# A change to a kernel

A Trainium2 kernel in raw Bass. Each change is traced through the code before it is run; then its result is given, and at the end why.

## The inputs

From the reference program:

~~~python
D_MODEL = 1024
BATCH = 1
SEQ = 256
DEPTH = 2
N_META = 16
D_MIX = D_MODEL
POOL_WIDTH = D_MIX // 4
POOL_WINDOWS = (2, 4, 8, 16)
POOL_GROUP = POOL_WIDTH // len(POOL_WINDOWS)
CONV_WIDTH = D_MIX // 4
CONV_K = 3
GLA_WIDTH = D_MIX // 2
GLA_HEADS = 4
GLA_DV = GLA_WIDTH // GLA_HEADS
GLA_DK = GLA_DV // 2
GLA_KW = GLA_HEADS * GLA_DK
GLA_GATE_RANK = 16
GLA_TAU = 16.0
GLA_CHUNK = 64
D_FF = 2816
FFN_RESID = 0.5
EPS = 1e-6
PROJ_SIZES = (POOL_WIDTH, CONV_WIDTH, CONV_WIDTH, CONV_WIDTH, GLA_KW, GLA_KW, GLA_WIDTH, GLA_GATE_RANK, GLA_WIDTH)
D_PROJ = sum(PROJ_SIZES)
kernel_name = 'hymba_pool_conv_gla_macaron_block'
_drawn_inputs = setup_inputs
def setup_inputs(seed: int = 0) -> dict:
    key = jax.random.key(seed)
    ks = jax.random.split(key, 22)
    f32 = jnp.float32
    nrm = lambda k, shape, s: jax.random.normal(k, shape, f32) * s
    gain = lambda k, shape: 1.0 + 0.02 * jax.random.normal(k, shape, f32)
    return {
        'x': nrm(ks[0], (BATCH, SEQ, D_MODEL), 1.0),
        'meta': nrm(ks[1], (N_META, D_MODEL), 1.0),
        'ffn1_pre': gain(ks[2], (DEPTH, D_MODEL)),
        'ffn1_post': gain(ks[3], (DEPTH, D_MODEL)),
        'ffn1_wg': nrm(ks[4], (DEPTH, D_MODEL, D_FF), D_MODEL ** -0.5),
        'ffn1_wu': nrm(ks[5], (DEPTH, D_MODEL, D_FF), D_MODEL ** -0.5),
        'ffn1_wd': nrm(ks[6], (DEPTH, D_FF, D_MODEL), D_FF ** -0.5),
        'mix_pre': gain(ks[7], (DEPTH, D_MODEL)),
        'mix_post': gain(ks[8], (DEPTH, D_MODEL)),
        'w_in': nrm(ks[9], (DEPTH, D_MODEL, D_PROJ), D_MODEL ** -0.5),
        'pool_w': nrm(ks[10], (DEPTH, len(POOL_WINDOWS), POOL_GROUP, POOL_GROUP), POOL_GROUP ** -0.5),
        'pool_scale': gain(ks[11], (DEPTH, POOL_WIDTH)),
        'conv_w': nrm(ks[12], (DEPTH, CONV_K, CONV_WIDTH), CONV_K ** -0.5),
        'gla_w2': nrm(ks[13], (DEPTH, GLA_GATE_RANK, GLA_KW), GLA_GATE_RANK ** -0.5),
        'gla_b2': nrm(ks[14], (DEPTH, GLA_KW), 0.01),
        'gla_norm': gain(ks[15], (DEPTH, GLA_WIDTH)),
        'w_out': nrm(ks[16], (DEPTH, D_MIX, D_MODEL), D_MIX ** -0.5),
        'ffn2_pre': gain(ks[17], (DEPTH, D_MODEL)),
        'ffn2_post': gain(ks[18], (DEPTH, D_MODEL)),
        'ffn2_wg': nrm(ks[19], (DEPTH, D_MODEL, D_FF), D_MODEL ** -0.5),
        'ffn2_wu': nrm(ks[20], (DEPTH, D_MODEL, D_FF), D_MODEL ** -0.5),
        'ffn2_wd': nrm(ks[21], (DEPTH, D_FF, D_MODEL), D_FF ** -0.5),
    }
def setup_inputs(seed=0):
    import zlib
    import numpy as np
    out = dict(_drawn_inputs(seed))
    spreads = {}
    factors = {'ffn1_post': 3.232,
     'mix_post': 2.691,
     'pool_scale': 12.181,
     'gla_b2': 8.0,
     'gla_norm': 13.593,
     'ffn2_pre': 4.072,
     'ffn2_post': 16.417}
    for name, (base, spread) in spreads.items():
        noise = np.random.default_rng([zlib.crc32(name.encode()), seed]).standard_normal(out[name].shape)
        drawn = base * np.exp(spread * noise) if base else spread * noise
        out[name] = __import__('jax').numpy.asarray(drawn.astype(out[name].dtype))
    for name, factor in factors.items():
        out[name] = (out[name] * factor).astype(out[name].dtype)
    return out
~~~

## The kernel

This version passes the check below. Parts that the changes do not touch are left out, as marked.

~~~python
from contextlib import ExitStack
import numpy as np
import concourse.bass as bass
from concourse import mybir
ALU = mybir.AluOpType
ACT = mybir.ActivationFunctionType
F32 = mybir.dt.float32
F32R = mybir.dt.float32r
I32 = mybir.dt.int32
U32 = mybir.dt.uint32
P = 128
NMETA = 16
D = 1024
KT = D // P
FF = 2816
FT = FF // P
GROUPS = FT // 2
HEADS = 4
EPS = 1e-6
RING = 4
UNIT = 2048
DOWN_K = (6, 6, 5, 5)
LOG_DECAY_MIN = -50.0
MIX_UNITS = 14
TAU = 16.0
WARM_START, WARM_BOUNDARY = 6, 3
C_QK = 1024
C_GLOW = 2048
PROJ = (("v0", 1536), ("v1", 1792), ("pool", 0), ("cb", 256), ("cc", 512), ("cu", 768), ("g0", 2064), ("g1", 2320))
OUT = {name: n + 1 for n, name in enumerate(("q", "k", "pool", "cb", "cc", "cu", "g0", "g1"))}
EVACS = len(OUT)
POOL_WINDOWS = (2, 4, 8, 16)
BASE = 4
LEVELS = (8, 16, 32)
MASKED = 1 + len(LEVELS)
TAILED = 3
JOBS = MASKED + 4
# ... lines 38 to 51 left out
def trunk(nc, x, meta, ffn1_pre, ffn1_post, ffn1_wg, ffn1_wu, ffn1_wd, mix_pre, mix_post, w_in,
          pool_w, pool_scale, conv_w, gla_w2, gla_b2, gla_norm, w_out,
          ffn2_pre, ffn2_post, ffn2_wg, ffn2_wu, ffn2_wd, consts, out):
    SEQ = x.shape[1]
    T = SEQ + NMETA
    DEPTH = w_in.shape[0]
    TAIL = T - 2 * P
    FFN_UNITS = 2 * GROUPS + 4 * len(DOWN_K)
    phases = []
    u0 = 0
    for layer in range(DEPTH):
        for kind in ("ffn1", "mix", "ffn2"):
# ... lines 64 to 71 left out
    NB = len(phases)
    def weights(ph):
        wg, wu, wd = (ffn1_wg, ffn1_wu, ffn1_wd) if ph["kind"] == "ffn1" else (ffn2_wg, ffn2_wu, ffn2_wd)
        tiled = lambda w: w[ph["layer"]].rearrange("(k p) n -> p k n", p=P)
        return tiled(wg), tiled(wu), tiled(wd)
    ctx = ExitStack()
    with ctx:
        def sb(name, shape, dt=F32):
            return ctx.enter_context(nc.sbuf_tensor(name, shape, dt))
        def sem(name):
            return ctx.enter_context(nc.semaphore(name))
# ... lines 83 to 102 left out
        sq_odd = sb("sq_odd", [P, 2, T])
        mean4 = sb("mean4", [P, T // 4])
        root4 = sb("root4", [P, T // 4])
        def mask(n, rows, cols):
            at = P + 2 * T + n * 32
            return cst[0:rows, at:at + cols].bitcast(U32)
        ffn_floats = 2 * FT * T + 8 * T
        PAD = 16
# ... lines 111 to 115 left out
        def place(name, shape, dt=F32):
            n = 4 * int(np.prod(shape[1:]))
            t = nc.alloc_sbuf_tensor_at(name, shape, dt, offset=arena_at + laid[0])
            laid[0] += n
            assert laid[0] <= arena_bytes, (name, laid[0], arena_bytes)
            return t
# ... lines 122 to 136 left out
        lt = place("lt", [P, 2, T])
        dec = place("dec", [P, 2, 2, T])
        qd = place("qd", [P, 2, 2, T])
        kd = place("kd", [P, 2, 2, T])
# ... lines 141 to 147 left out
        yq_lo = place("yq_lo", [P, 4, T], F32R)
        mid = place("mid", [P, 2, T // BASE])
        z_pad = place("z_pad", [P, 2, 2 + T])
        glow = z_pad[0:NMETA, 0, 2:2 + T]
        y_tmp = sq_odd
        inv_dec = lt
        c_b = lt
        y_head = v
        o_sq2 = kd
        sq_even = dec[:, 0]
        f_flat = f[:, :, :].rearrange("p k t -> p (k t)")
        n_win = 2 * (PAD + T)
        pool_in, win_a, win_b = (f_flat[:, i * n_win:(i + 1) * n_win].rearrange("p (a t) -> p a t", a=2)
                                 for i in range(3))
        ps = ctx.enter_context(nc.psum_tensor("ps", [P, 8, 512], F32))
        raw_in = [sem(f"raw_in{i}") for i in range(RING)]
        unit_hi = sem("unit_hi")
        unit_lo = sem("unit_lo")
        unit_used = sem("unit_used")
# ... lines 167 to 176 left out
        ones_set = sem("ones_set")
# ... lines 178 to 182 left out
        xl_ready = sem("xl_ready")
        sq_ready = sem("sq_ready")
        ss_pre = sem("ss_pre")
        pre_root = sem("pre_root")
        pre_inv = sem("pre_inv")
# ... lines 188 to 194 left out
        gate_ready = sem("gate_ready")
        silu_done = sem("silu_done")
        up_evac = sem("up_evac")
        hid_mul = sem("hid_mul")
        hid_hi_ready = sem("hid_hi_ready")
        hid_lo_ready = sem("hid_lo_ready")
        pair_out = sem("pair_out")
        sq_pair = sem("sq_pair")
        sq_used = sem("sq_used")
        ss_post = sem("ss_post")
        done_out = sem("done_out")
        m_evac = sem("m_evac")
        m_cleared = sem("m_cleared")
        half_done = sem("half_done")
        tile_done = sem("tile_done")
        z_mm = sem("z_mm")
        z_out = sem("z_out")
        lt_step = sem("lt_step")
        dec_arg = sem("dec_arg")
# ... lines 214 to 244 left out
        C = {}
# ... lines 246 to 254 left out
        def col(name, layer, i):
            base, per = C[name]
            c = base + layer * per + i
            return par[:, c:c + 1]
        def load_rows(eng, name, src, per, landed):
            r0 = C[name][0]
            if name == "conv_w":
                by_tile = src.rearrange("l j (a p) -> (l j a) p", p=P)
            else:
                by_tile = src.rearrange("l (a p) -> (l a) p", p=P)
            eng.dma_start(par_rows[r0:r0 + DEPTH * per, :], by_tile).then_inc(landed, 16)
        def f32(ap):
            return ap.bitcast(F32)
        def quarters(x_, t0):
            return x_[:, t0:T].rearrange("p (j t) -> p j t", j=4)
        def squares(blk, pair):
            if phases[blk]["kind"] == "mix":
                return sq_odd if pair % 2 else sq_even
            return sq_all[:, 2 * pair:2 * pair + 2]
        def spread(ph_t0, n):
            w = (T - ph_t0) // 4
            src = ps[:, 4:8, 0:w]
            return src if n == 1 else src.unsqueeze(1).to_broadcast([P, n, 4, w])
        def last_of(ph, what):
            return ph["u0"] + what + 1 + RING
        UP_UNITS = 2 * GROUPS
        def job_bank(j):
            return 4 + 2 * (j % 2)
        @block.sync
        def _(sp):
            def load(slot, value, *copies):
                sp.wait_ge(unit_lo, value)
                for dst, src in copies:
                    sp.dma_start(dst, src).then_inc(raw_in[slot], 16)
            def first_unit():
                wg, wu, _ = weights(phases[0])
                dst = raw[:, 0].rearrange("p (s k n) -> p s k n", s=2, k=4)
                sp.dma_start(meta_tok[:, :], meta).then_inc(x_in[0], 16)
                for half in range(2):
                    cols, ks = slice(half * 512, half * 512 + 512), slice(2 * half, 2 * half + 2)
                    for tt in range(2):
                        sp.dma_start(x_tok[:, tt, cols], x[0, tt * P:(tt + 1) * P, cols]).then_inc(x_in[half], 16)
                    if half:
                        sp.dma_start(dst[:, 0, ks], wg[:, ks, 0:256]).then_inc(raw_in[0], 16)
                    sp.dma_start(dst[:, 1, ks], wu[:, ks, 0:256]).then_inc(raw_in[0] if half else first_in, 16)
            def other_rows():
                for name, src, per in rows[1:]:
                    load_rows(sp, name, src, per, par_in)
            def constant_loads():
                sp.dma_start(cst[:, P:], consts[:, P:]).then_inc(masks_in, 16)
                sp.dma_start(w2[:, :, :], gla_w2.rearrange("l r n -> r l n")).then_inc(mix_in, 16)
                for l in range(DEPTH):
                    sp.dma_start(w_glow[:, l * KT:(l + 1) * KT, :],
                                 w_in[l].rearrange("(k p) n -> p k n", p=P)[:, :, C_GLOW:C_GLOW + NMETA])\
                      .then_inc(glow_in, 16)
                sp.wait_ge(zeroed, 1)
                for g in range(2):
                    sp.dma_start(wp[g * 64:g * 64 + 64, :, :, g * 64:g * 64 + 64].rearrange("c l a d -> c (l a) d"),
                                 pool_w.rearrange("l (a g) c d -> g c (l a) d", g=2)[g]).then_inc(mix_in, 16)
# ... lines 314 to 317 left out
                    def up_unit(j, value, cols):
                        slot = (u0 + j) % RING
                        dst = raw[:, slot].rearrange("p (s k n) -> p s k n", s=2, k=4)
                        ks = slice(4 * (j % 2), 4 * (j % 2) + 4)
                        load(slot, value, (dst[:, 0], wg[:, ks, cols]), (dst[:, 1], wu[:, ks, cols]))
# ... lines 323 to 345 left out
                    def block_unit(j, w, k0, nk, c0, n):
                        slot = (u0 + j) % RING
                        dst = raw[:, slot, 0:nk * n].rearrange("p (k n) -> p k n", k=nk)
                        half = nk // 2
                        load(slot, u0 + j + 1, (dst[:, 0:half], w[:, k0:k0 + half, c0:c0 + n]),
                             (dst[:, half:nk], w[:, k0 + half:k0 + nk, c0:c0 + n]))
# ... lines 352 to 363 left out
        def _(act):
            dummies = iter(range(tables.shape[1]))
            def load_table(function):
                n = next(dummies)
                act.activation(tables[:, n:n + 1], ones[:, 0:1], function)
            act.dma_start(cst[:, 0:P], consts[:, 0:P]).then_inc(ident_in, 16)
            load_rows(act, *rows[0], gain_in)
            act.dma_start(raw[:, 0, 0:512].rearrange("p (k n) -> p k n", k=2), weights(phases[0])[0][:, 0:2, 0:256])\
               .then_inc(first_in, 16)
            act.wait_ge(ones_set, 1)
            load_table(ACT.Copy)
            def high(slot, n, arrived, free):
                act.wait_ge(raw_in[slot], arrived)
                act.wait_ge(unit_used, free)
                act.activation(w_hi[:, slot, 0:n], raw[:, slot, 0:n], ACT.Copy).then_inc(unit_hi, 1)
            def high_unit(u, n):
                high(u % RING, n, 32 * (u // RING + 1), u + 1)
            def split_h(bnd, gain, layer, t0):
                for kk in range(KT):
                    act.wait_ge(h_ready, 8 * bnd + kk + 1)
                    act.activation(x_hi[:, kk, t0:T], h[:, kk, t0:T], ACT.Copy,
                                   scale=col(gain, layer, kk)).then_inc(xh_ready, 1)
                    act.activation(f[:, kk, t0:T], h[:, kk, t0:T], ACT.Square).then_inc(sq_ready, 1)
            def pair_evac(blk, pair, bank, t0, sem_, count):
                src = ps[:, bank:bank + 2, 0:T - t0]
                mix = phases[blk]["kind"] == "mix"
                if pair < 3:
                    act.wait_ge(sem_, count)
                    if pair == 2 and mix:
                        act.wait_ge(sq_used, 2 * phases[blk]["m"] + 1)
                    dst = squares(blk, pair)
                    act.activation(dst[:, :, t0:T], src, ACT.Square).then_inc(sq_pair, 1)
                    act.activation(f[:, 2 * pair:2 * pair + 2, t0:T], src, ACT.Copy).then_inc(pair_out, 1)
                else:
                    if mix:
                        act.wait_ge(sq_used, 2 * phases[blk]["m"] + 2)
                    dst = squares(blk, 3)
                    act.wait_ge(tile_done, blk + 1)
                    act.activation(dst[:, 0, t0:T], src[:, 0], ACT.Square).then_inc(sq_pair, 1)
                    act.wait_ge(sem_, count)
                    act.activation(dst[:, 1, t0:T], src[:, 1], ACT.Square).then_inc(sq_pair, 1)
            def high_x(kk):
                act.wait_ge(h_ready, kk + 1)
                act.activation(x_hi[:, kk, :], h[:, kk, :], ACT.Copy, scale=col("ffn1_pre", 0, kk)).then_inc(xh_ready, 1)
            def first_high(half):
                tiles = lambda w: w[:, 0].rearrange("p (s n) -> p s n", s=2)[:, :, 512 * half:512 * half + 512]
                if half:
                    act.wait_ge(raw_in[0], 32)
                else:
                    act.wait_ge(first_in, 32)
                act.activation(tiles(w_hi), tiles(raw), ACT.Copy).then_inc(unit_hi if half else first_hi, 1)
# ... lines 415 to 422 left out
            for kk in range(KT):
                act.activation(f[:, kk, :], h[:, kk, :], ACT.Square).then_inc(sq_ready, 1)
            act.wait_ge(eps_set, 1)
            load_table(ACT.Sqrt)
            for ph in phases:
# ... lines 428 to 432 left out
                w4 = (T - t0) // 4
                act.wait_ge(ss_pre, bnd + 1)
                act.activation(mean4[:, 0:w4], ps[:, 4, 0:w4], ACT.Sqrt, bias=eps[:, :],
                               scale=1.0 / D).then_inc(pre_root, 1)
# ... lines 437 to 439 left out
                if ph["kind"] != "mix":
                    fi = ph["f"]
                    def group(parity, ua, i4, i32, idx, dst, first=False):
                        high(ua % RING, UNIT, i32 + 32 * (ua // RING + 1), i4 + (ua + 1))
                        if first:
                            load_table(ACT.Silu)
                        act.wait_ge(gate_ready, idx)
                        act.activation(gate[:, parity, :, t0:T], gate[:, parity, :, t0:T], ACT.Silu)\
                           .then_inc(silu_done, 1)
                        high((ua + 1) % RING, UNIT, i32 + 32 * ((ua + 1) // RING + 1), i4 + (ua + 2))
                        act.wait_ge(hid_mul, idx)
                        act.activation(dst, up[:, parity, :, t0:T], ACT.Copy).then_inc(hid_hi_ready, 1)
# ... lines 452 to 468 left out
                else:
                    m, t1 = ph["m"], ph["t_out"]
                    def ahead(j):
                        high_unit(u0 + j, UNIT)
                    def decays(j):
                        act.wait_ge(dec_arg, JOBS * m + j + 1)
                        n = T if j < TAILED or j == JOBS - 1 else 2 * P
                        if j == 0:
                            act.activation(inv_dec[:, :, :], dec[:, 0], ACT.Exp, scale=-1.0 / TAU).then_inc(inv_exp, 1)
                            act.wait_ge(inv_exp, m + 1)
                        act.activation(dec[:, j % 2, :, 0:n], dec[:, j % 2, :, 0:n], ACT.Exp, scale=1.0 / TAU)\
                           .then_inc(dec_exp, 1)
# ... lines 481 to 545 left out
                    def high_y(dst, src, **kw):
                        act.activation(dst, src, ACT.Copy, **kw).then_inc(y_hi, 1)
# ... lines 548 to 557 left out
                    for p_ in range(2):
                        act.wait_ge(o_mm, 2 * m + p_ + 1)
                        act.activation(o_sq2[:, p_], ps[:, 4 + 2 * p_:6 + 2 * p_, 0:T], ACT.Square).then_inc(o_sq, 1)
                    act.wait_ge(o_sum, m + 1)
                    act.activation(la[:, 0, :], ps[:, 3, 0:T], ACT.Sqrt, bias=eps[:, :], scale=1.0 / P)\
# ... lines 563 to 592 left out
        def _(v_):
            own = [0]
            def mark(ins):
                ins.then_inc(dve, 1)
                own[0] += 1
                return own[0]
            def low(slot, n, count):
                v_.wait_ge(unit_hi, count)
                v_.tensor_tensor(w_lo[:, slot, 0:n], raw[:, slot, 0:n], f32(w_hi[:, slot, 0:n]), ALU.subtract)\
                  .then_inc(unit_lo, 1)
            def low_unit(u, n):
                low(u % RING, n, u + 1)
            def tok(r, a, t0):
                return r[:, t0:T].unsqueeze(1).to_broadcast([P, a, T - t0])
            def new_h(bnd, post, pre, layer, layer_pre, t0, final):
                def low_x(kk):
                    v_.wait_ge(xh_ready, 8 * bnd + kk + 1)
                    v_.scalar_tensor_tensor(x_lo[:, kk, t0:T], h[:, kk, t0:T], col(pre, layer_pre, kk),
                                            f32(x_hi[:, kk, t0:T]), ALU.mult, ALU.subtract).then_inc(xl_ready, 1)
                c = {}
                def scale(kk, n):
                    v_.wait_ge(pair_out, 4 * (bnd - 1) + kk // 2 + 1)
                    fq = f[:, kk, t0:T].rearrange("p (j t) -> p j t", j=4) if n == 1 else \
                        f[:, kk:kk + 2, t0:T].rearrange("p k (j t) -> p k j t", j=4)
                    c[kk] = c[kk + n - 1] = mark(v_.tensor_tensor(fq, fq, spread(t0, n), ALU.mult))
                def add(kk):
                    v_.wait_ge(dve, c[kk])
                    v_.scalar_tensor_tensor(h[:, kk, t0:T], f[:, kk, t0:T], col(post, layer, kk),
                                            h[:, kk, t0:T], ALU.mult, ALU.add).then_inc(h_ready, 1)
                v_.wait_ge(post_bc, bnd)
                for kk in range(KT):
# ... lines 624 to 628 left out
                if not final:
# ... lines 630 to 632 left out
                    if phases[bnd]["kind"] == "mix":
                        v_.wait_ge(pre_inv, bnd + 1)
                        v_.wait_ge(glow_mm, phases[bnd]["m"] + 1)
                        w4 = T // 4
                        for j in range(4):
# ... lines 638 to 641 left out
            def invert(root, count, done, t0):
                w4 = (T - t0) // 4
                v_.wait_ge(root, count)
                v_.reciprocal(root4[:, 0:w4], mean4[:, 0:w4]).then_inc(done, 1)
            def other_parameters():
                v_.wait_ge(ends_tr, 1 + KT + 1)
                c = mark(v_.tensor_copy(par[:, n_first:n_rows], ps[:, 6, T + n_first:T + n_rows]))
                v_.wait_ge(dve, c)
                for name in ("ffn1_post", "ffn2_post"):
                    cs = slice(C[name][0], C[name][0] + DEPTH * KT)
                    last = v_.tensor_scalar(par[:, cs], par[:, cs], 0.5, None, ALU.mult)
                c = mark(last)
                v_.wait_ge(dve, c)
                v_.sem_inc(par_ready, 1)
# ... lines 656 to 661 left out
            def first_low(half):
                tiles = lambda w: w[:, 0].rearrange("p (s n) -> p s n", s=2)[:, :, 512 * half:512 * half + 512]
                if half:
                    v_.wait_ge(unit_hi, 1)
                else:
                    v_.wait_ge(first_hi, 1)
                v_.tensor_tensor(tiles(w_lo), tiles(raw), f32(tiles(w_hi)), ALU.subtract)\
                  .then_inc(unit_lo if half else first_lo, 1)
            v_.wait_ge(ends_tr, 1)
            v_.tensor_copy(par[:, 0:n_first], ps[:, 7, T:T + n_first]).then_inc(par_ready, 1)
            def low_x(kk):
                v_.wait_ge(xh_ready, kk + 1)
                v_.scalar_tensor_tensor(x_lo[:, kk, :], h[:, kk, :], col("ffn1_pre", 0, kk),
                                        f32(x_hi[:, kk, :]), ALU.mult, ALU.subtract).then_inc(xl_ready, 1)
# ... lines 676 to 689 left out
            POST = {"ffn1": "ffn1_post", "mix": "mix_post", "ffn2": "ffn2_post"}
            PRE = {"ffn1": "ffn1_pre", "mix": "mix_pre", "ffn2": "ffn2_pre"}
            for ph in phases:
                u0, layer, bnd, t0 = ph["u0"], ph["layer"], ph["b"], ph["t_in"]
                low_unit(u0 + 3, UNIT)
                if ph["kind"] != "mix":
                    fi = ph["f"]
                    def group(parity, ua, i4, idx, first=False):
                        low(ua % RING, UNIT, i4 + (ua + 1))
                        if first:
                            v_.wait_ge(r_pre_out, bnd + 1)
                        v_.wait_ge(unit_used, i4 + (ua + 2))
                        v_.wait_ge(hid_lo_ready, idx)
                        bank = 4 * parity
                        v_.tensor_tensor(gate[:, parity, :, t0:T], ps[:, bank:bank + 2, 0:T - t0],
                                         tok(r_pre, 2, t0), ALU.mult).then_inc(gate_ready, 1)
                        v_.tensor_tensor(up[:, parity, :, t0:T], ps[:, bank + 2:bank + 4, 0:T - t0],
                                         tok(r_pre, 2, t0), ALU.mult).then_inc(up_evac, 1)
                        low((ua + 1) % RING, UNIT, i4 + (ua + 2))
# ... lines 709 to 730 left out
                    def ahead(j):
                        low_unit(u0 + j, UNIT)
                    def by_block(x_, bs, n):
                        return x_[:, :, 0:n].rearrange("p a (n s) -> p a n s", s=bs)
# ... lines 735 to 760 left out
                    def keys_of(j):
                        if j == 0:
                            return lambda x_: x_[:, :, :]
                        if j == JOBS - 1:
                            return (lambda x_: x_[:, :, 0:2 * P])
                        bs = 2 * BASE << (j - 1)
                        n, hf = (T if T % bs == 0 else 2 * P), bs // 2
                        return (lambda x_: by_block(x_, bs, n)[:, :, :, 0:hf])
                    def k_decay(j):
                        v_.wait_ge(dec_exp, JOBS * m + j + 1)
                        if j >= 2:
                            v_.wait_ge(job_mm, JOBS * m + j - 1)
                        keys = keys_of(j)
                        d = dec[:, j % 2] if j else inv_dec
                        v_.tensor_tensor(keys(kd[:, j % 2]), keys(k), keys(d), ALU.mult).then_inc(k_dec, 1)
# ... lines 776 to 789 left out
                    def low_y(n, kk, src):
                        v_.wait_ge(y_hi, 8 * m + n)
                        hi, lo = (yq_hi, yq_lo) if kk < 4 else (x_hi, x_lo)
                        v_.tensor_tensor(lo[:, kk, :], src, f32(hi[:, kk, :]), ALU.subtract).then_inc(y_lo, 1)
                    def out_of_psum(name, dst, bank, used, by=r_pre):
                        v_.wait_ge(unit_used, last_of(ph, used))
                        v_.tensor_tensor(dst, ps[:, bank:bank + 2, 0:T], tok(by, 2, 0), ALU.mult).then_inc(m_evac, 1)
# ... lines 797 to 871 left out
                    def gated(a):
                        v_.wait_ge(g_silu, 2 * m + a // 2 + 1)
                        return v_.scalar_tensor_tensor(y_head[:, a, :], ps[:, 4 + a, 0:T], col("gla_norm", layer, a),
                                                       g_out[:, a, :], ALU.mult, ALU.mult)
# ... lines 876 to 889 left out
                for n in range(2):
                    v_.wait_ge(sq_pair, 5 * bnd + 4 + n)
                    last = v_.tensor_copy(f[:, 6 + n, t_end:T], ps[:, 6 + n, 0:T - t_end])
                last.then_inc(pair_out, 1)
                invert(post_root, bnd + 1, post_inv, t_end)
                final = bnd == NB - 1
                nx = phases[min(bnd + 1, NB - 1)]
                new_h(bnd + 1, POST[ph["kind"]], PRE[nx["kind"]], layer, nx["layer"], t_end, final)
            v_.wait_ge(ends_tr, 2 + KT + 4)
            v_.tensor_copy(out_tok[:, 1, 512:1024], ps[:, 3, :]).then_inc(staged[3], 1)
        @block.gpsimd
        def _(pool):
            pool.memset(wp[:, :, :, :], 0.0).then_inc(zeroed, 1)
            pool.sem_inc(hid_lo_ready, 1)
            pool.sem_inc(hid_lo_ready, 1)
            for ph in phases:
                bnd, t0 = ph["b"], ph["t_in"]
                if ph["kind"] != "mix":
                    fi = ph["f"]
                    def group(parity, idx, dst_hi, dst_lo):
                        pool.wait_ge(silu_done, idx)
                        pool.wait_ge(up_evac, idx + 2)
                        pool.tensor_tensor(up[:, parity, :, t0:T], gate[:, parity, :, t0:T],
                                           up[:, parity, :, t0:T], ALU.mult).then_inc(hid_mul, 1)
                        pool.wait_ge(hid_hi_ready, idx)
                        pool.tensor_tensor(dst_lo, up[:, parity, :, t0:T], f32(dst_hi), ALU.subtract)\
                            .then_inc(hid_lo_ready, 1)
                    group(0, GROUPS * fi + 1, hid_hi[:, 0:2, t0:T], hid_lo[:, 0:2, t0:T])
                    with pool.Fori(0, GROUPS // 2) as i:
                        for g in (1, 2):
                            tiles = bass.ds(i * 4 + 2 * g, 2)
                            group(g % 2, i * 2 + (GROUPS * fi + g + 1), hid_hi[:, tiles, t0:T], hid_lo[:, tiles, t0:T])
                else:
                    m = ph["m"]
                    pool.wait_ge(ss_pre, bnd + 1)
                    pool.memset(s_c[:, :, :, :], 0.0)
                    pool.memset(s_last[:, :, :, :], 0.0)
                    pool.memset(s_all.rearrange("p c h t -> p (c h) t")[:, :, 0:P], 0.0)
                    pool.memset(z_pad[:, :, 0:2], 0.0)
                    pool.memset(qd[:, 1], 0.0)
                    pool.memset(kd[:, 1], 0.0)
                    for w in (pool_in, win_a, win_b):
# ... lines 932 to 934 left out
                    def q_decay(j):
                        pool.wait_ge(dec_exp, JOBS * m + j + 1)
                        if j >= 2:
                            pool.wait_ge(job_mm, JOBS * m + j - 1)
                        if j == 0:
                            queries = lambda x_: x_[:, :, :]
                        elif j == JOBS - 1:
                            queries = lambda x_: x_[:, :, 2 * P:T]
                        else:
                            bs = 2 * BASE << (j - 1)
                            n = T if T % bs == 0 else 2 * P
                            by = lambda x_: x_[:, :, 0:n].rearrange("p a (n s) -> p a n s", s=bs)
                            queries = lambda x_: by(x_)[:, :, :, bs // 2:bs]
                        pool.tensor_tensor(queries(qd[:, j % 2]), queries(q), queries(dec[:, j % 2]), ALU.mult)\
                            .then_inc(q_dec, 1)
                    pool.wait_ge(masks_in, 16)
                    pool.wait_ge(m_evac, EVACS * m + OUT["q"])
                    step = [8 * m]
                    def own(ins):
                        ins.then_inc(pool_own, 1)
                        step[0] += 1
                        pool.wait_ge(pool_own, step[0])
                    now = slice(PAD, PAD + T)
                    back = lambda n: slice(PAD - n, PAD - n + T)
                    lo_, hi_ = slice(0, 64), slice(64, P)
                    for j in range(3):
                        q_decay(j)
                    pool.wait_ge(m_evac, EVACS * m + OUT["pool"])
                    own(pool.tensor_tensor(win_a[:, :, now], pool_in[:, :, now], pool_in[:, :, back(1)], ALU.add))
                    own(pool.tensor_tensor(win_b[:, :, now], win_a[:, :, now], win_a[:, :, back(2)], ALU.add))
                    q_decay(3)
                    own(pool.tensor_tensor(y_tmp[lo_, 0, :], win_a[lo_, 0, now], inv_count[lo_, 0], ALU.mult))
                    own(pool.tensor_tensor(y_tmp[hi_, 0, :], win_b[hi_, 0, now], inv_count[hi_, 0], ALU.mult))
                    own(pool.tensor_tensor(win_a[:, 1, now], win_b[:, 1, now], win_b[:, 1, back(4)], ALU.add))
                    q_decay(4)
                    own(pool.tensor_tensor(y_tmp[lo_, 1, :], win_a[lo_, 1, now], inv_count[lo_, 1], ALU.mult))
                    own(pool.tensor_tensor(win_b[hi_, 1, now], win_a[hi_, 1, now], win_a[hi_, 1, back(8)], ALU.add))
                    own(pool.tensor_tensor(y_tmp[hi_, 1, :], win_b[hi_, 1, now], inv_count[hi_, 1], ALU.mult))
                    pool.tensor_tensor(y_tmp[:, :, :], y_tmp[:, :, :], pool_in[:, :, now], ALU.subtract)\
                        .then_inc(pool_win, 1)
                    assert step[0] == 8 * (m + 1)
                    for j in range(5, JOBS):
                        q_decay(j)
        @block.tensor
        def _(pe):
            def mm3(out_, wh, wl, xh, xl, first, last):
                pe.matmul(out_, wh, xh, start=first, stop=False)
                pe.matmul(out_, wh, xl, start=False, stop=False)
                return pe.matmul(out_, wl, xh, start=False, stop=last)
            def unit(slot, count, view, k_list, m_list, bank, xs, t0, k_first, k_last, high=None, low=None,
                     m_sets=None, after=None, before_last=None, at=-1, between=None):
                pe.wait_ge(unit_lo, count)
                xh, xl = xs
                m_sets = m_sets or [m_list]
                def low_part(kk, kg, ms_):
                    pe.wait_ge(*low(kg))
                    for mm in ms_:
                        last = pe.matmul(ps[:, bank + mm, 0:T - t0], view(w_hi, kk, mm), xl[:, kg, t0:T],
                                         start=False, stop=kg == k_last)
                    return last
                for n, ms_ in enumerate(m_sets):
                    for kk, kg in enumerate(k_list):
                        if before_last and n == len(m_sets) - 1 and kk == at % len(k_list):
                            before_last()
                        outs = [ps[:, bank + mm, 0:T - t0] for mm in ms_]
                        if high:
                            pe.wait_ge(*high(kg))
                        for o, mm in zip(outs, ms_):
                            if not high:
                                last = mm3(o, view(w_hi, kk, mm), view(w_lo, kk, mm), xh[:, kg, t0:T], xl[:, kg, t0:T],
                                           kg == k_first, kg == k_last)
                            else:
                                pe.matmul(o, view(w_hi, kk, mm), xh[:, kg, t0:T], start=kg == k_first, stop=False)
                                pe.matmul(o, view(w_lo, kk, mm), xh[:, kg, t0:T], start=False, stop=False)
                        if high and kk:
                            low_part(kk - 1, kg - 1, ms_)
                    if high:
                        last = low_part(kk, kg, ms_)
                    if after and n < len(m_sets) - 1 and after[n] is not None:
                        last.then_inc(after[n], 1)
                    if between and n == 0:
                        between()
                last.then_inc(unit_used, 1)
            def up_view(slot):
                def view(w, kk, mm):
                    tiles = w[:, slot].rearrange("p (s k n) -> p s k n", s=2, k=4)
                    return tiles[:, mm // 2, kk, (mm % 2) * P:(mm % 2 + 1) * P]
                return view
            def k_view(slot, nk, n):
                def view(w, kk, mm):
                    return w[:, slot, 0:nk * n].rearrange("p (k n) -> p k n", k=nk)[:, kk, mm * P:(mm + 1) * P]
                return view
            def add_tile(bank, src, t0, first, last):
                w4 = (T - t0) // 4
                for j in range(4):
                    ins = pe.matmul(ps[32 * j:32 * j + 32, bank, 0:w4], ones[:, 0:32],
                                    src[:, t0 + j * w4:t0 + (j + 1) * w4], start=first, stop=last)
                return ins
            def spread_roots(t0, done):
                w4 = (T - t0) // 4
                for j in range(4):
                    ins = pe.matmul(ps[:, 4 + j, 0:w4], ones[32 * j:32 * j + 1, 0:P], root4[32 * j:32 * j + 1, 0:w4],
                                    start=True, stop=True)
                ins.then_inc(done, 1)
            def sum_pair(blk, t0, pair):
                pe.wait_ge(sq_pair, 5 * blk + pair + 1)
                mix = phases[blk]["kind"] == "mix"
                if pair == 0 and mix:
                    pe.wait_ge(pair_out, 4 * blk + 2)
                for n in range(2):
                    last = add_tile(3, squares(blk, pair)[:, n], t0, pair == 0 and n == 0, False)
                if pair < 2 and mix:
                    last.then_inc(sq_used, 1)
            def sum_tile(blk, t0, n):
                pe.wait_ge(sq_pair, 5 * blk + 4 + n)
                last = add_tile(3, squares(blk, 3)[:, n], t0, False, n == 1)
                if n == 1:
                    last.then_inc(ss_post, 1)
            def opening(ph, view_of, t0):
                u0, bnd = ph["u0"], ph["b"]
                def spread_pre():
                    pe.wait_ge(pre_inv, bnd + 1)
                    if ph["kind"] == "mix":
                        pe.wait_ge(glow_out, ph["m"] + 1)
                    spread_roots(t0, pre_bc)
                def decay_gate():
                    pe.wait_ge(r_pre_out, bnd + 1)
                    pe.wait_ge(mix_in, 48)
                    for a in range(2):
                        last = pe.matmul(ps[:, 4 + a, 0:T], w2[:, ph["layer"], a * P:(a + 1) * P], glow, start=True,
                                         stop=True)
                    last.then_inc(z_mm, 1)
                def with_low(j):
# ... lines 1068 to 1079 left out
                for j in range(2):
# ... lines 1081 to 1084 left out
                    for kk in range(4):
                        kg = 4 * j + kk
                        if bnd == 0 and kg == 0:
                            pe.wait_ge(first_lo, 1)
                        if bnd == 0 and kg == 2:
                            pe.wait_ge(unit_lo, 1 + RING)
                        pe.wait_ge(xh_ready, 8 * bnd + kg + 1)
                        for mm in range(4):
                            o = ps[:, mm, 0:T - t0]
                            pe.matmul(o, view(w_hi, kk, mm), x_hi[:, kg, t0:T], start=kg == 0, stop=False)
                            pe.matmul(o, view(w_lo, kk, mm), x_hi[:, kg, t0:T], start=False, stop=False)
                    if bnd == 0 and j == 0:
                        with_low(0)
                if bnd == 0:
                    pe.wait_ge(par_in, 16 * (len(rows) - 1))
                    pe.wait_ge(h_ready, KT)
                    pe.transpose(ps[:, 6, T:T + n_rows], par_rows[0:n_rows, :], ident[0:n_rows, 0:n_rows])\
                      .then_inc(ends_tr, 1)
                pe.wait_ge(sq_ready, 8 * bnd + 8)
                for kk in range(KT):
                    last = add_tile(4, f[:, kk], t0, kk == 0, kk == KT - 1)
                last.then_inc(ss_pre, 1)
                if ph["kind"] == "mix":
                    pe.wait_ge(glow_ready, 1)
                    w4 = T // 4
                    for kk in range(KT):
                        for j in range(4):
                            last = pe.matmul(ps[32 * j:32 * j + NMETA, 5, 0:w4], w_glow[:, ph["layer"] * KT + kk, :],
                                             h[:, kk, j * w4:(j + 1) * w4], start=kk == 0, stop=kk == KT - 1)
                    last.then_inc(glow_mm, 1)
                if bnd:
                    with_low(0)
                    if ph["kind"] != "mix":
                        spread_pre()
                    with_low(1)
# ... lines 1120 to 1122 left out
            def stay_warm(bank, products):
                for _ in range(products):
                    pe.matmul(ps[:, bank, 0:T], ones[:, 0:P], ones[:, :], start=True, stop=True)
            for _ in range(RING):
                pe.sem_inc(unit_used, 1)
            pe.wait_ge(ones_set, 1)
            stay_warm(0, WARM_START)
# ... lines 1130 to 1146 left out
            for ph in phases:
                u0, layer, bnd, t0 = ph["u0"], ph["layer"], ph["b"], ph["t_in"]
                xs = (x_hi, x_lo)
                if ph["kind"] != "mix":
                    fi = ph["f"]
                    def group(parity, ja, i4, idx):
                        pe.wait_ge(up_evac, idx)
                        for j in range(2):
                            u = u0 + ja + j
                            unit(u % RING, i4 + (u + 1 + RING), up_view(u % RING), range(4 * j, 4 * j + 4), range(4),
                                 4 * parity, xs, t0, 0, KT - 1)
# ... lines 1158 to 1168 left out
                    def hid_tile(kg):
                        return (hid_lo_ready, GROUPS * fi + kg // 2 + 1 + 2)
                    for pair in range(KT // 2):
                        if pair >= 2:
                            pe.wait_ge(pair_out, 4 * bnd + pair - 1)
                        k0 = 0
                        for j, nk in enumerate(DOWN_K):
                            u = d0 + 4 * pair + j
                            kw = {}
                            if pair == 0:
                                kw = dict(high=hid_tile, low=hid_tile)
                            if pair == 3 and j == 3:
                                def all_sums():
                                    for p_ in range(3):
                                        sum_pair(bnd, t0, p_)
                                    sum_tile(bnd, t0, 0)
                                kw = dict(m_sets=[[0], [1]], after=[tile_done], before_last=all_sums)
                            unit(u % RING, u + 1 + RING, k_view(u % RING, nk, 256), range(k0, k0 + nk), range(2),
                                 4 + 2 * (pair % 2), hid, t0, 0, FT - 1, **kw)
                            k0 += nk
                    sum_tile(bnd, t0, 1)
                    t_end = t0
                else:
                    m, t1 = ph["m"], ph["t_out"]
                    t_end = t1
                    names = [n_ for n_, _ in PROJ]
                    def part(name, bank, k0, k1):
                        u = u0 + 2 + names.index(name)
                        view = k_view(u % RING, 8, 256)
                        if k0 == 0:
                            pe.wait_ge(unit_lo, u + 1 + RING)
                        for kk in range(k0, k1):
                            for mm in range(2):
                                last = mm3(ps[:, bank + mm, 0:T], view(w_hi, kk, mm), view(w_lo, kk, mm), x_hi[:, kk, :],
                                           x_lo[:, kk, :], kk == 0, kk == KT - 1)
                        if k1 == KT:
                            last.then_inc(unit_used, 1)
                    def wait_out(name):
                        pe.wait_ge(m_evac, EVACS * m + OUT[name])
                    def taken(n):
                        pe.wait_ge(cp_out, MASKED * m + n)
                    def act_has(n):
                        pe.wait_ge(act_out, 5 * m + n)
# ... lines 1212 to 1215 left out
                        def score(s0, rows, r, at, a, s, t):
                            h_ = slice(64 * r, 64 * r + 64)
                            n = t.stop - t.start
                            return pe.matmul(ps[s0:s0 + rows, bank + r, at:at + n], kd[h_, j % 2, a, s], qd[h_, j % 2, a, t],
                                             start=True, stop=True)
# ... lines 1221 to 1307 left out
                    def out_unit(j, bank, **kw):
                        u = u0 + j
                        kh = 4 * (j % 2)
                        unit(u % RING, u + 1 + RING, k_view(u % RING, 4, 512), range(kh, kh + 4), range(4),
                             bank, xs if kh else (yq_hi, yq_lo), t1, 0, KT - 1, **kw)
                    def spread_o():
                        pe.wait_ge(o_inv, m + 1)
                        pe.wait_ge(og_done, m + 1)
                        for hh in range(HEADS):
                            last = pe.matmul(ps[:, 4 + hh, 0:T], ones[32 * hh:32 * hh + 1, 0:P],
                                             la[32 * hh:32 * hh + 1, 1, :], start=True, stop=True)
                        last.then_inc(o_bc, 1)
                    pe.wait_ge(o_root, m + 1)
                    y_waits = dict(high=lambda kg: (y_hi, 8 * m + kg + 1), low=lambda kg: (y_lo, 8 * m + kg + 1))
                    out_unit(10, 0, m_sets=[[2, 3], [0, 1]], between=lambda: wait_out("g1"), before_last=spread_o, at=2,
                             **y_waits)
                    out_unit(11, 0, **y_waits)
                    out_unit(12, 4)
                    out_unit(13, 4, m_sets=[[0, 1], [2], [3]], after=[half_done, tile_done],
                             between=lambda: (sum_pair(bnd, t1, 0), sum_pair(bnd, t1, 1)),
                             before_last=lambda: (sum_pair(bnd, t1, 2), sum_tile(bnd, t1, 0)))
                    sum_tile(bnd, t1, 1)
                pe.wait_ge(post_root, bnd + 1)
                stay_warm(3, 1)
                pe.wait_ge(post_inv, bnd + 1)
                pe.wait_ge(pair_out, 4 * bnd + 4)
                spread_roots(t_end, post_bc)
                stay_warm(3, WARM_BOUNDARY)
            for half in range(2):
                for tt in range(2):
# ... lines 1338 to 1342 left out
_INS = ["x", "meta", "ffn1_pre", "ffn1_post", "ffn1_wg", "ffn1_wu", "ffn1_wd", "mix_pre", "mix_post", "w_in",
        "pool_w", "pool_scale", "conv_w", "gla_w2", "gla_b2", "gla_norm", "w_out",
        "ffn2_pre", "ffn2_post", "ffn2_wg", "ffn2_wu", "ffn2_wd"]
def kernel(**inputs):
    import concourse.bacc as bacc
    from concourse.bass_utils import run_bass_kernel_spmd
    nc = bacc.Bacc("TRN2", target_bir_lowering=False, num_devices=1)
    arrays = {f"in_{n}": np.ascontiguousarray(inputs[n]) for n in _INS}
    arrays["in_consts"] = shape_constants(inputs["x"].shape[1] + NMETA)
    args = [nc.dram_tensor(n, a.shape, mybir.dt.from_np(a.dtype), kind="ExternalInput").ap()
            for n, a in arrays.items()]
    out = nc.dram_tensor("out", inputs["x"].shape, F32, kind="ExternalOutput").ap()
    trunk(nc, *args, out)
    r = run_bass_kernel_spmd(nc, [arrays], core_ids=[0])
    return r.results[0]["out"]
~~~

## The check

Each version is built for the chip and then run in the instruction-level simulator with its race detector on. The run must end, and the outputs must be finite and agree with the reference within bounds. A version can fail by a data race, a semaphore race, a deadlock, NaN or inf, wrong values, a read of memory that it has not written, or a refusal by the build. The simulator fills memory that was never written with NaN and refuses most reads of bytes that still belong to an earlier tile. The race detector takes semaphore waits and drains, with what follows from them, as order. Queue order serves between TensorE's matmuls and transposes, except in the row-tile case below; on another engine it does not order a compute instruction's write after an earlier compute instruction's read, whatever the distance. It also counts as data races, when nothing orders them, two engines on one PSUM bank and 32-partition quadrant, reads included; two matmuls from different row tiles of one tiling mode into one bank and quadrant; and two Pool instructions in which different Q7 cores both read or both write the same 16 partitions, the cores being counted from each operand's start partition. A wait on an engine's compute instruction covers its earlier compute instructions. Most reads of SBUF or PSUM bytes last written under another tensor's name are refused, padding included.

## Change 1, to the kernel above

~~~diff
--- before.py
+++ after.py
@@ -154,7 +154,6 @@
         c_b = lt
         y_head = v
         o_sq2 = kd
-        sq_even = dec[:, 0]
         f_flat = f[:, :, :].rearrange("p k t -> p (k t)")
         n_win = 2 * (PAD + T)
         pool_in, win_a, win_b = (f_flat[:, i * n_win:(i + 1) * n_win].rearrange("p (a t) -> p a t", a=2)
@@ -201,6 +200,9 @@
         pair_out = sem("pair_out")
         sq_pair = sem("sq_pair")
         sq_used = sem("sq_used")
+        sq_acc = sem("sq_acc")
+        sq_step = sem("sq_step")
+        h_acc = sem("h_acc")
         ss_post = sem("ss_post")
         done_out = sem("done_out")
         m_evac = sem("m_evac")
@@ -269,7 +271,7 @@
             return x_[:, t0:T].rearrange("p (j t) -> p j t", j=4)
         def squares(blk, pair):
             if phases[blk]["kind"] == "mix":
-                return sq_odd if pair % 2 else sq_even
+                return sq_odd if pair % 2 else dec[:, pair // 2]
             return sq_all[:, 2 * pair:2 * pair + 2]
         def spread(ph_t0, n):
             w = (T - ph_t0) // 4
@@ -389,14 +391,12 @@
                 mix = phases[blk]["kind"] == "mix"
                 if pair < 3:
                     act.wait_ge(sem_, count)
-                    if pair == 2 and mix:
-                        act.wait_ge(sq_used, 2 * phases[blk]["m"] + 1)
                     dst = squares(blk, pair)
                     act.activation(dst[:, :, t0:T], src, ACT.Square).then_inc(sq_pair, 1)
                     act.activation(f[:, 2 * pair:2 * pair + 2, t0:T], src, ACT.Copy).then_inc(pair_out, 1)
                 else:
                     if mix:
-                        act.wait_ge(sq_used, 2 * phases[blk]["m"] + 2)
+                        act.wait_ge(sq_used, phases[blk]["m"] + 1)
                     dst = squares(blk, 3)
                     act.wait_ge(tile_done, blk + 1)
                     act.activation(dst[:, 0, t0:T], src[:, 0], ACT.Square).then_inc(sq_pair, 1)
@@ -902,8 +902,27 @@
             pool.memset(wp[:, :, :, :], 0.0).then_inc(zeroed, 1)
             pool.sem_inc(hid_lo_ready, 1)
             pool.sem_inc(hid_lo_ready, 1)
+            def add_h_squares(bnd, t0):
+                pool.wait_ge(sq_ready, 8 * bnd + 1)
+                for kk in range(1, KT):
+                    pool.wait_ge(sq_ready, 8 * bnd + kk + 1)
+                    pool.tensor_tensor(f[:, 0, t0:T], f[:, 0, t0:T], f[:, kk, t0:T], ALU.add).then_inc(h_acc, 1)
+                    pool.wait_ge(h_acc, (KT - 1) * bnd + kk)
+            def add_squares(blk, pairs, t0):
+                acc = squares(blk, 0)
+                for pair in range(1, pairs):
+                    pool.wait_ge(sq_pair, 5 * blk + pair + 1)
+                    ins = pool.tensor_tensor(acc[:, :, t0:T], acc[:, :, t0:T], squares(blk, pair)[:, :, t0:T], ALU.add)
+                    ins.then_inc(sq_step, 1)
+                    step_[0] += 1
+                    pool.wait_ge(sq_step, step_[0])
+                if pairs == 2:
+                    pool.sem_inc(sq_used, 1)
+                pool.tensor_tensor(acc[:, 0, t0:T], acc[:, 0, t0:T], acc[:, 1, t0:T], ALU.add).then_inc(sq_acc, 1)
+            step_ = [0]
             for ph in phases:
                 bnd, t0 = ph["b"], ph["t_in"]
+                add_h_squares(bnd, t0)
                 if ph["kind"] != "mix":
                     fi = ph["f"]
                     def group(parity, idx, dst_hi, dst_lo):
@@ -919,6 +938,7 @@
                         for g in (1, 2):
                             tiles = bass.ds(i * 4 + 2 * g, 2)
                             group(g % 2, i * 2 + (GROUPS * fi + g + 1), hid_hi[:, tiles, t0:T], hid_lo[:, tiles, t0:T])
+                    add_squares(bnd, 3, t0)
                 else:
                     m = ph["m"]
                     pool.wait_ge(ss_pre, bnd + 1)
@@ -975,6 +995,7 @@
                     assert step[0] == 8 * (m + 1)
                     for j in range(5, JOBS):
                         q_decay(j)
+                    add_squares(bnd, 2, ph["t_out"])
         @block.tensor
         def _(pe):
             def mm3(out_, wh, wl, xh, xl, first, last):
@@ -1036,15 +1057,14 @@
                     ins = pe.matmul(ps[:, 4 + j, 0:w4], ones[32 * j:32 * j + 1, 0:P], root4[32 * j:32 * j + 1, 0:w4],
                                     start=True, stop=True)
                 ins.then_inc(done, 1)
-            def sum_pair(blk, t0, pair):
-                pe.wait_ge(sq_pair, 5 * blk + pair + 1)
-                mix = phases[blk]["kind"] == "mix"
-                if pair == 0 and mix:
+            def sum_pairs(blk, t0):
+                pe.wait_ge(sq_acc, blk + 1)
+                add_tile(3, squares(blk, 0)[:, 0], t0, True, False)
+                if phases[blk]["kind"] == "mix":
                     pe.wait_ge(pair_out, 4 * blk + 2)
-                for n in range(2):
-                    last = add_tile(3, squares(blk, pair)[:, n], t0, pair == 0 and n == 0, False)
-                if pair < 2 and mix:
-                    last.then_inc(sq_used, 1)
+                    pe.wait_ge(sq_pair, 5 * blk + 3)
+                    for n in range(2):
+                        add_tile(3, squares(blk, 2)[:, n], t0, False, False)
             def sum_tile(blk, t0, n):
                 pe.wait_ge(sq_pair, 5 * blk + 4 + n)
                 last = add_tile(3, squares(blk, 3)[:, n], t0, False, n == 1)
@@ -1100,10 +1120,8 @@
                     pe.wait_ge(h_ready, KT)
                     pe.transpose(ps[:, 6, T:T + n_rows], par_rows[0:n_rows, :], ident[0:n_rows, 0:n_rows])\
                       .then_inc(ends_tr, 1)
-                pe.wait_ge(sq_ready, 8 * bnd + 8)
-                for kk in range(KT):
-                    last = add_tile(4, f[:, kk], t0, kk == 0, kk == KT - 1)
-                last.then_inc(ss_pre, 1)
+                pe.wait_ge(h_acc, (KT - 1) * (bnd + 1))
+                add_tile(4, f[:, 0], t0, True, True).then_inc(ss_pre, 1)
                 if ph["kind"] == "mix":
                     pe.wait_ge(glow_ready, 1)
                     w4 = T // 4
@@ -1179,8 +1197,7 @@
                                 kw = dict(high=hid_tile, low=hid_tile)
                             if pair == 3 and j == 3:
                                 def all_sums():
-                                    for p_ in range(3):
-                                        sum_pair(bnd, t0, p_)
+                                    sum_pairs(bnd, t0)
                                     sum_tile(bnd, t0, 0)
                                 kw = dict(m_sets=[[0], [1]], after=[tile_done], before_last=all_sums)
                             unit(u % RING, u + 1 + RING, k_view(u % RING, nk, 256), range(k0, k0 + nk), range(2),
@@ -1324,8 +1341,7 @@
                     out_unit(11, 0, **y_waits)
                     out_unit(12, 4)
                     out_unit(13, 4, m_sets=[[0, 1], [2], [3]], after=[half_done, tile_done],
-                             between=lambda: (sum_pair(bnd, t1, 0), sum_pair(bnd, t1, 1)),
-                             before_last=lambda: (sum_pair(bnd, t1, 2), sum_tile(bnd, t1, 0)))
+                             before_last=lambda: (sum_pairs(bnd, t1), sum_tile(bnd, t1, 0)))
                     sum_tile(bnd, t1, 1)
                 pe.wait_ge(post_root, bnd + 1)
                 stay_warm(3, 1)
~~~

### Trace

1. The diff, in order.
 - `sq_even` is dropped; mix `squares` becomes `dec[:, pair // 2]` for even pairs (pair 0 in `dec[:, 0]`, pair 2 in `dec[:, 1]`).
 - New semaphores `sq_acc`, `sq_step`, `h_acc`.
 - ACT `pair_evac`: the mix wait before pair 2 goes; the one before pair 3 becomes `sq_used >= m + 1`.
 - Pool gains `add_h_squares` (folds f[:, 1..7] into f[:, 0]) and `add_squares` (folds pairs into `squares(blk, 0)`, then its two tiles), called in each phase.
 - PE: `sum_pair` becomes `sum_pairs` (bank 3), with the `pair_out` wait moved behind the first `add_tile`.
 - PE `opening`: one `add_tile(4, f[:, 0], ...)` after `h_acc`.
 - The FFN and mix callers change; the mix `between` hook of unit 13 disappears.

2. Does `h_acc` count correctly? For bnd 0 the Pool increments for kk = 1..7 and waits 1..7; PE waits 7. For bnd 5 it waits 36..42 and PE waits 42. Each add follows `sq_ready >= 8*bnd + kk + 1`, so at kk = 7 it has the eighth square. Every in-place add is followed by a wait on its own completion, so reading f[:, 0] again is ordered. The counts match.

3. Can f be overwritten under the Pool? The next writers are ACT's `pair_evac` Copy in an FFN, and the pool-window data in a mix. Pool's own mix memsets come after `pool.wait_ge(ss_pre, bnd + 1)`. `pair_evac` waits for a PE product issued after the `ss_pre` matmul, which itself waited for all seven adds. DVE writes of `pool_in` sit behind `unit_used` of a projection unit, after the opening on PE. Ordered.

4. Is bank 4 free when PE writes the single `add_tile`? DVE reads banks 4 to 7 in the boundary's scale step. `h_ready` for all eight tiles precedes the eight squares, which precede h_acc = 7*(bnd+1). The transitive chain still covers those reads. The four matmuls each use `start=True, stop=True` on their own quadrant, and a lone product needs no group.

5. FFN `add_squares(bnd, 3, t0)`: acc is `sq_all[:, 0:2]`. Pair 1 waits sq_pair 5*blk+2 and pair 2 waits 5*blk+3. Both in-place adds are followed by the matching `sq_step` wait. The last add folds tile 1 into tile 0 and raises `sq_acc` to blk+1. PE reads tile 0 after that and gets six tiles' squares; `sum_tile` adds the remaining two. `sq_step` goes up by 2 in an FFN and 1 in a mix, tracked by `step_[0]`, which is bound before the first call. The sum is complete.

6. Deadlock in the FFN? PE's `before_last` runs in the final set, after `tile_done` was attached to the first set. ACT's squares for pairs 0 to 2 need only earlier down products. Pool reaches `add_squares` after its groups, whose inputs are all earlier. `sum_tile(.., 0)` needs `tile_done`, already issued. No cycle.

7. FFN bank 3: is an earlier reader still active there? Pairs use banks 4+2*(pair % 2) onward, so bank 3 held an up-projection output evacuated through `up_evac`. The `hid_tile` waits of pair 0 reach the later groups, and Pool group products wait `up_evac`. No new reader was introduced.

8. Mix: is `dec[:, 1]` free for pair 2? Its last decay use is job 7, whose products precede the `o_mm` that ACT waits for before `o_sq2`. The write keeps the tensor name `dec`, and covers t_out:T, the range PE reads. The job lines are left out, but nothing printed keeps `dec[:, 1]` alive later.

9. Mix: `sq_odd` is written by pair 1, then by pair 3. Pool reads it in `add_squares(bnd, 2, ...)`, waits `sq_step`, then does `pool.sem_inc(sq_used, 1)`. ACT waits m+1 before pair 3. The final Pool add touches only `dec[:, 0]`. ACT no longer waits before pair 2, which has its own half of `dec`. The overwrite is protected.

10. Mix deadlock: `sum_pairs` waits sq_acc blk+1, needing pair 1; then pair_out 4*blk+2; then sq_pair 5*blk+3, needing pair 2, released by `half_done` on the first set of unit 13. These precede `before_last`, at kk = 3 of the third set. The end is reachable.

11. Mix bank 3: who reads it last? Units 10 and 11 leave results in banks 0 to 3. ACT evacuates `ps[:, bank:bank + 2, 0:T - t0]`, banks 2 and 3 being the second pair, since units 12 and 13 fill 4 to 7. For pair 1 ACT issues:
 - `act.activation(dst[:, :, t0:T], src, ACT.Square).then_inc(sq_pair, 1)`
 - `act.activation(f[:, 2 * pair:2 * pair + 2, t0:T], src, ACT.Copy).then_inc(pair_out, 1)`
 The Copy reads bank 3 after the Square has signalled.

12. What does PE hold when it first writes bank 3? The code is `pe.wait_ge(sq_acc, blk + 1)`, then `add_tile(3, squares(blk, 0)[:, 0], t0, True, False)`, and only then `pe.wait_ge(pair_out, 4 * blk + 2)`. The removed code waited for `pair_out` before its first `add_tile`. Does `sq_acc` imply the Copy? Pool's only ACT wait in this block is `sq_pair >= 5*blk + 2`, met by the Square of pair 1. A wait covers earlier instructions, and the Copy is later. With blk = 1 (first mix): sq_pair 7 is reached, Pool adds, sq_acc is 2, PE writes with pair_out guaranteed only at 5 by that chain (pair 0's Copy), while 6 is required.

13. Could another PE wait before `before_last` supply the order? Unit 12 and unit 13 wait only `unit_lo`. That descends from ACT's `high` of unit 13, whose slot was freed by unit 9, so it need not follow the pair 1 Copy. The ACT lines that place it are partly left out. The explicit old wait sat inside unit 13, after its `unit_lo` wait, which would have been redundant had `unit_lo` carried this order. `half_done` and `tile_done` are signals from PE, not to it. The sq_pair 5*blk+3 wait would cover the Copy but also comes after the first write.

14. Consequence: PE writes columns 0 to (T-t0)/4 of bank 3 in all four quadrants while ACT may read the same bank. The Trainium skill's PSUM page says a TensorE write and a ScalarE read on one bank and quadrant at once is a collision, not arbitrated by the chip. It is also a plain write-after-read hazard: the sums can replace columns of bank 3 before they reach f. In practice two Pool adds usually outlast the Copy, but that duration is no ordering edge.

15. Legality: the operands of the new Pool adds are all SBUF fp32 starting at partition 0, so in them each core keeps its own 16 partitions.

16. Ranking: the counts, sums, Pool self-ordering and `dec` reuse hold. The unordered pair is ACT's pair 1 Copy of bank 3 against the first `add_tile(3, ...)` of the mix. It has no printed closing edge and is first met in phase 1. No deadlock or earlier fault precedes it. The forecast is a data race on PSUM bank 3.

Verdict before the run: it fails with a data race (chance of passing: 6 in 100).

### Result

The version failed with a data race.

~~~text
PsumBankConflict: PSUM bank conflict (core 0): PE WRITE(ps) and the earlier Activation READ(ps) both use PSUM bank 3, partitions 0-31, and nothing orders them: the earlier instruction is Activation instruction #179 and engine PE is only synchronized with Activation instructions through #178.
Prior Instruction I-995 : ACT Activation out=[dt.float32@f_set+544:[[2176, 128], [1, 544]]] in=[dt.float32@ps_set+1024:[[4096, 128], [512, 2], [1, 272]], 0, 1, 0] func=ActivationFunctionType.Copy  update:S[pair_out]++1
Current Instruction I-5235 :  PE Matmult wait:S[sq_acc]>=2 out=[dt.float32@ps_set+1536:[[4096, 32], [1, 68]]] in=[dt.float32@dec_64_set:[[1088, 128], [1, 68]], dt.float32@ones_set:[[272, 128], [1, 32]]] start_tensor_calc=True stop_tensor_calc=False tile_size=(128, 32) tile_position=(0, 0) 
~~~

## Trying a fix

Step 12 found it. Activation #179, I-995, is the pair 1 Copy reading banks 2 and 3. PE's I-5235 waits only `sq_acc` >= 2, which covers Activation through #178, the Square. The mix wait for `pair_out` 6 must precede the first `add_tile`.

~~~diff
--- before.py
+++ after.py
@@ -1060,7 +1060,9 @@
             def sum_pairs(blk, t0):
                 pe.wait_ge(sq_acc, blk + 1)
+                mix = phases[blk]["kind"] == "mix"
+                if mix:
+                    pe.wait_ge(pair_out, 4 * blk + 2)
                 add_tile(3, squares(blk, 0)[:, 0], t0, True, False)
-                if phases[blk]["kind"] == "mix":
-                    pe.wait_ge(pair_out, 4 * blk + 2)
+                if mix:
                     pe.wait_ge(sq_pair, 5 * blk + 3)
                     for n in range(2):
~~~

With `pair_out` at 4*blk+2, PE is ordered after the Copy of bank 3 before any sum matmul. The Copy needs no signal that PE gives after this wait, so no new cycle appears, and no count changes. FFN sums keep their order. The remaining risk is a second fault in the reuse of `dec[:, 1]`, `f` or the folded squares, which rests partly on left-out job and evacuation lines. Chance of passing: 84 in 100.

The patched version passed the check.

The pass confirms that the moved `pair_out` wait closes the only fault that the check reported, and it cures that fault. It gives up a possible overlap of the first sum matmuls with ACT's Copy in the mix; the folding on Pool stays whole. A `pair_out` wait on Pool before `sq_acc` would order the same pair. The order of the left-out job lines is shown by the simulator only, since the patched version was not run on a chip.

## Why change 1 failed

The deciding rule is in the message: TensorE writing and ScalarE reading one bank and quadrant is a conflict when nothing orders them; by the Trainium skill's PSUM page the two at once collide on the chip, with no arbitration. Before the change, `sum_pair` held PE at `pair_out` before its first write to the bank in the mix. A chip would be exposed to the collision or to overwritten columns if the Copy ran late; neither version was run on one.

The trace in hindsight. The forecast before the run was right. Steps 11 and 12 decided it, and their counts hold for the first mix.

Step 13 could not exclude an order through `unit_lo`, because the ACT lines are partly left out; "synchronized with Activation instructions through #178" settles that doubt. Steps 3, 7 and 8 leaned on left-out lines for the window data, the first FFN groups and the decay jobs; the patched version, which keeps those parts, clears them for the simulator only.

To carry over. When a wait on one semaphore is replaced by a chain through another engine, check which of the source engine's instructions the chain covers: a signal raised by a first read of a PSUM bank does not cover a second read of that bank issued after it.
